# A change to a kernel

A Trainium2 kernel in raw Bass. Each change is traced through the code before it is run; then its result is given, and at the end why.

## The inputs

From the reference program:

~~~python
D_MODEL = 2048
BATCH = 1
SEQ = 512
DEPTH = 2
DEC_BATCH = 8
DEC_SEQ = 4
PAST_LEN = 4096
PAGE_SIZE = 128
PLE_DIM = 256
CONV_W = 4
EPS = 1e-6
N_EVEN = (DEPTH + 1) // 2
N_ODD = DEPTH // 2
DN_HEADS = 8
DN_DK = 128
DN_DV = 128
DN_W = DN_HEADS * DN_DV
DN_QKV = 2 * DN_HEADS * DN_DK + DN_W
DN_CHUNK = 64
GLA_HEADS = 4
GLA_DK = 128
GLA_DV = 256
GLA_KW = GLA_HEADS * GLA_DK
GLA_W = GLA_HEADS * GLA_DV
GLA_RANK = 16
GLA_GATE_NORM = 16.0
GLA_CHUNK = 16
AB_SIZES = (DN_QKV, DN_HEADS, DN_HEADS, DN_W, GLA_KW, GLA_KW, GLA_W, GLA_RANK, GLA_W)
AB_IN = sum(AB_SIZES)
AB_OUT = DN_W + GLA_W
SSD_HEADS = 16
SSD_HEADDIM = 64
SSD_W = SSD_HEADS * SSD_HEADDIM
SSD_GROUPS = 4
SSD_STATE = 64
SSD_XBC = SSD_W + 2 * SSD_GROUPS * SSD_STATE
SSD_CHUNK = 64
LRU_W = 1024
LRU_BLOCKS = 16
LRU_BS = LRU_W // LRU_BLOCKS
LRU_C = 8.0
CD_SIZES = (SSD_W, SSD_XBC, SSD_HEADS, LRU_W, LRU_W)
CD_IN = sum(CD_SIZES)
CD_OUT = SSD_W + LRU_W
kernel_name = 'hybrid_deltanet_gla_ssd_rglru_step'
~~~

The reference program's inputs, by name, type and shape:

~~~text
x_prompt: float32 [1, 512, 2048]
x_sample: float32 [8, 4, 2048]
state_dn: float32 [1, 8, 8, 128, 128]
state_dn_conv: float32 [1, 8, 3, 3072]
state_gla: float32 [1, 8, 4, 128, 256]
state_ssd: float32 [1, 8, 16, 64, 64]
state_ssd_conv: float32 [1, 8, 3, 1536]
state_lru: float32 [1, 8, 1024]
state_lru_conv: float32 [1, 8, 3, 1024]
p_prompt: float32 [2, 1, 512, 256]
p_sample: float32 [2, 8, 4, 256]
norm_g: float32 [2, 2048]
final_norm: float32 [2048]
ab_w_in: float32 [1, 2048, 7200]
dn_conv_w: float32 [1, 4, 3072]
dn_a_log: float32 [1, 8]
dn_dt_bias: float32 [1, 8]
dn_norm: float32 [1, 128]
gla_wa2: float32 [1, 16, 512]
gla_ba: float32 [1, 512]
gla_norm: float32 [1, 256]
ab_w_out: float32 [1, 2048, 2048]
cd_w_in: float32 [1, 2048, 4624]
ssd_conv_w: float32 [1, 4, 1536]
ssd_conv_b: float32 [1, 1536]
ssd_a_log: float32 [1, 16]
ssd_dt_bias: float32 [1, 16]
ssd_d: float32 [1, 16]
ssd_norm: float32 [1, 1024]
lru_conv_w: float32 [1, 4, 1024]
lru_conv_b: float32 [1, 1024]
lru_wa: float32 [1, 16, 64, 64]
lru_ba: float32 [1, 1024]
lru_wx: float32 [1, 16, 64, 64]
lru_bx: float32 [1, 1024]
lru_lambda: float32 [1, 1024]
cd_w_out: float32 [1, 2048, 2048]
ple_w_proj: float32 [2, 256, 2048]
ple_norm: float32 [2, 2048]
ple_w_gate: float32 [2, 2048, 2048]
~~~

## The kernel

This version passes the check below. Parts that the changes do not touch are left out, as marked.

~~~python
from contextlib import ExitStack
import concourse.bass as bass
from concourse import mybir
F32, F32R, BF16, U16 = mybir.dt.float32, mybir.dt.float32r, mybir.dt.bfloat16, mybir.dt.uint16
ALU = mybir.AluOpType
ACT = mybir.ActivationFunctionType
P = 128
D_MODEL, SEQ, NB, LS = 2048, 512, 8, 4
NS = NB * LS
T = SEQ + NS
NT = SEQ // P
KT = D_MODEL // P
# ... lines 13 to 15 left out
GLA_H, GLA_KW, GLA_W, GLA_R = 4, 512, 1024, 16
SSD_H, SSD_W, SSD_G, SSD_N = 16, 1024, 4, 64
SSD_XBC = SSD_W + 2 * SSD_G * SSD_N
LRU_W = 1024
TAPS = 4
HALF = T // 2
D0 = SEQ - HALF
ROW_COLS = 32
CUT = SEQ // 2
WT = slice(SEQ - CUT, SEQ - CUT + T)
AB_BETA, AB_A, AB_Z = DN_QKV, DN_QKV + DN_H, DN_QKV + 2 * DN_H
AB_GQ = AB_Z + DN_W
AB_GK = AB_GQ + GLA_KW
AB_GV = AB_GK + GLA_KW
AB_LR = AB_GV + GLA_W
AB_GZ = AB_LR + GLA_R
CD_XBC = SSD_W
CD_DT = CD_XBC + SSD_XBC
CD_ZL = CD_DT + SSD_H
CD_XL = CD_ZL + LRU_W
def column_tiles():
    tiles = []
    for h in range(DN_H):
        tiles += [("ab", 0, (c + P * h,), "ab", ("dn", h), part)
                  for c, part in ((0, "x"), (DN_W, "x"), (2 * DN_W, "x"), (AB_Z, "z"))]
    tiles.insert(1, ("ab", 0, (AB_BETA, AB_LR), "ab", None, "rows"))
    for h in range(GLA_H):
        tiles += [("ab", 0, (c,), "ab", ("gla", h), part)
                  for c, part in ((AB_GQ + P * h, "x"), (AB_GK + P * h, "x"), (AB_GV + 2 * P * h, "v"),
                                  (AB_GV + 2 * P * h + P, "v"), (AB_GZ + 2 * P * h, "z"), (AB_GZ + 2 * P * h + P, "z"))]
    tiles += [("abo", 0, (P * c,), "out0", None, None) for c in range(KT)]
    tiles += [("gate", 0, (P * c,), "gate0", None, None) for c in range(KT)]
    bc = [("cd", 0, (CD_XBC + SSD_W + P * c,), "cd", ("bc", 0), "x") for c in range(4)]
    tiles += bc[:1] + [("cd", 0, (CD_DT,), "cd", None, "rows")] + bc[1:]
    for p in range(SSD_H // 2):
        tiles += [("cd", 0, (c + P * p,), "cd", ("ssd", p), part) for c, part in ((CD_XBC, "x"), (0, "z"))]
    n = LRU_W // P
    order = [(j, part) for j in range(n - 2) for part in "xz"] + [(j, part) for part in "xz" for j in (n - 2, n - 1)]
    tiles += [("cd", 0, ((CD_XL if part == "x" else CD_ZL) + P * j,), "cd", ("lru", j), part) for j, part in order]
    tiles += [("cdo", 0, (P * c,), "out1", None, None) for c in range(KT)]
    tiles += [("gate", 1, (P * c,), "gate1", None, None) for c in range(KT)]
    return tiles
def dn_groups():
    g = [("ssq", "dn_ln", 1), ("ssk", "dn_ln", 2), ("gbc", "dn_eg", 1), ("bbc", "dn_kb", 1), ("dm", "dn_D", 1),
         ("kk", "dn_at", 1), ("qk", "dn_qkt", 1), ("kt", "dn_kend", 1), ("vt", "dn_bv", 1)]
    for l in range(1, 7):
        g += [(f"x{l}", "dn_x", l), (f"y{l}", "dn_tt", l)]
    return g + [("wk", "dn_nwk", 1), ("u0", "dn_u", 1), ("ys", "y_smp", 1), ("us", "dn_u", 2), ("s0", "dn_s", 1), ("ss", "dn_snew", 1),
                ("u1", "dn_u", 3), ("s1", "dn_s", 2), ("u2", "dn_u", 4), ("s2", "dn_s", 3), ("u3", "dn_u", 5),
                ("s3", "dn_s", 4), ("o", "dn_o1", 1), ("n", "dn_ln", 3)]
def gla_groups(h):
    return ([("lg", "gl_m", 1)] if h == 0 else []) + [("qk", "gl_at", 1)] + [(f"l{l}", "gl_at", l + 2) for l in range(7)] + \
           [("kt", "gl_kend", 1), ("v0", "gl_v", 1), ("v1", "gl_v", 2), ("ys", "y_smp", 1 + DN_H), ("sA", "gl_s", 1), ("o0", "gl_o1", 1),
            ("o1", "gl_o1", 2)] + ([("lgn", "gl_m", 2)] if h + 1 < GLA_H else []) + [("sb0", "gl_snew", 1), ("sb1", "gl_snew", 2), ("n", "gl_ln", 1)]
# ... lines 70 to 76 stand in the diff
PER_UNIT = {"dn_ln": 3, "dn_kb": 2, "dn_x": 6, "dn_tt": 6, "dn_u": 5, "dn_s": 4, "gl_at": 8, "gl_v": 2, "gl_o1": 2,
            "gl_snew": 2, "gl_um": 1, "gl_ed": 7, "gl_E": 7, "gl_qkt": 7, "gl_osq": 2, "sp_D": 2, "bc_b": 2,
            "bc_cb": 4, "tail_copied": 1, "nrm_ln": 1}
UNITS = [("ab_rows", 0)] + [("dn", h) for h in range(DN_H)] + [("gla", h) for h in range(GLA_H)] + [("ab_tail", 0)]
UNITS_CD = [("cd_rows", 0), ("bc", 0)] + [("ssd", p) for p in range(SSD_H // 2)] + \
           [("lru", j) for j in range(LRU_W // P)] + [("cd_tail", 0)]
def group_table():
    order, count = [], {}
    def add(unit, name, reader, value):
        order.append((unit, name, reader, value))
    def once(unit, name, reader):
        count[reader] = count.get(reader, 0) + 1
        add(unit, name, reader, count[reader])
    for t in range(NT + 1):
        if t == NT:
            once(("setup", 0), "pv", "in_copied")
        for i in range(2):
            once(("setup", 0), f"x{t}{i}", "in_copied")
    once(("norm", 0), "n", "nrm_ln")
    once(("setup", 0), "h0", "in_copied")
    once(("setup", 0), "h1", "in_copied")
    for unit in UNITS:
        kind, h = unit
        if kind == "ab_rows":
            once(unit, "rq", "rows_copied")
            once(unit, "c0", "rows_copied")
        if kind == "dn":
            for n, r, i in dn_groups():
                add(unit, n, r, PER_UNIT.get(r, 1) * h + i)
        if kind == "gla":
            for n, r, i in gla_groups(h):
                add(unit, n, r, PER_UNIT.get(r, 1) * h + i)
        if kind == "ab_tail":
            for i in range(3):
                once(unit, f"t{i}", "tail_copied")
    for layer in range(2):
        if layer:
            for unit in UNITS_CD:
                kind, h = unit
                if kind == "cd_rows":
                    once(unit, "rq", "rows_copied")
                    once(unit, "eg", "rows_copied")
                    once(unit, "c0", "rows_copied")
                if kind == "bc":
                    add(unit, "bt", "bc_b", 1)
                    add(unit, "bts", "bc_b", 2)
                    for g in range(4):
                        add(unit, f"cb{g}", "bc_cb", g + 1)
                if kind == "ssd":
                    for n, r, i in ssd_groups(h):
                        add(unit, n, r, h // 2 + 1 if r == "sp_ln" else PER_UNIT.get(r, 1) * h + i)
                if kind == "lru":
                    add(unit, "r", "lr_r", h + 1)
                    add(unit, "i", "lr_i", h + 1)
                if kind == "cd_tail":
                    for i in range(3):
                        once(unit, f"t{i}", "tail_copied")
# ... lines 134 to 169 left out
def trunk(nc, I, O):
    with ExitStack() as ctx:
# ... lines 172 to 179 left out
        QH, NW = KT // 4, 6
        NQ = KT // QH
        w_raw = sb("w_raw", [P, NW, QH, P])
        with nc.sbuf_tensor("w_full", [P, NW, QH, P], F32) as w_full:
            pass
        w_hi, w_lo = sb("w_hi", [P, NW, QH, P], F32R), sb("w_lo", [P, NW, QH, P], F32R)
# ... lines 186 to 238 left out
        for u in UNITS + UNITS_CD:
            if u[0] in ("dn", "gla"):
# ... lines 241 to 254 left out
            return arena[:, T * c:T * (c + 1)]
        def tiles4(ap):
            return ap.rearrange("p (t i) -> p t i", t=NT)
        def bc4(ap):
            return ap.unsqueeze(1).broadcast_to([ap.shape[0], NT, ap.shape[1]])
        def block_at(ap, i, j, w=32):
            return ap[w * i:w * i + w, 0:SEQ].rearrange("p (t c) -> p t c", t=NT)[:, :, w * j:w * j + w]
        def tok(t):
            return (P * t, P) if t < NT else (SEQ, NS)
        TILES = column_tiles()
        GROUPS = group_table()
        NO = {(u, n): i for i, (u, n, _, _) in enumerate(GROUPS)}
        assert len(NO) == len(GROUPS)
        first = {}
        for d, t in enumerate(TILES):
            first.setdefault(t[3], d)
        ROWS = {t[3]: d for d, t in enumerate(TILES) if t[5] == "rows"}
        RAW = {}
        for d, t in enumerate(TILES):
            if t[4]:
                RAW.setdefault((t[4], t[5]), []).append(d)
        DIRECT = {d: i for u in (("dn", 0), ("bc", 0)) for i, d in enumerate(RAW[u, "x"])}
        CD = [("ssd", p) for p in range(SSD_H // 2)] + [("lru", j) for j in range(LRU_W // P)]
        for m, u in enumerate(CD):
            DIRECT[RAW[u, "x"][0]] = 2 * (m % 2)
            DIRECT[RAW[u, "z"][0]] = 2 * (m % 2) + 1
        def raw_tile(u, part="x", i=0):
            at = DIRECT[RAW[u, part][i]]
            return raws[:, T * at:T * at + T]
        def evicted(u, part="x", i=0):
            d = RAW[u, part][i]
            return S[f"dense_read{d % 2}"], d // 2 + 1
        staged = {}
        for units in (UNITS, UNITS_CD):
            tiles = [d for u in units for part in "xvz" for d in RAW.get((u, part), []) if d not in DIRECT]
            for i, d in enumerate(tiles):
                staged[d] = i
        count = [0, 0]
        for d in sorted(staged):
            e = sum(count) % 2
            count[e] += 1
            staged[d] = (staged[d], e, 16 * count[e])
        SL = KT
        NSL = SL * len(TILES)
        phases = ["ab", "out0", "gate0", "cd", "out1", "gate1"]
        ORDER = []
        for d, t in enumerate(TILES):
            if d in (first["out0"], first["out1"]):
                a, b = EARLY
                ORDER += [(d, k) for k in range(a)] + [(d + 1, k) for k in range(b)]
                ORDER += [(d, k) for k in range(a, SL)] + [(d + 1, k) for k in range(b, SL)]
            elif d - 1 not in (first["out0"], first["out1"]):
                ORDER += [(d, k) for k in range(SL)]
        POS = {dk: n for n, dk in enumerate(ORDER)}
        def tile_end(d):
            return POS[d, SL - 1] + 1
        def quarter_end(q):
            return POS[q // NQ, QH * (q % NQ) + QH - 1] + 1
        SPLITS = {}
        for q in range(NQ, NSL // QH):
            SPLITS.setdefault(max(QH * (q - NQ), quarter_end(q - NW) if q >= NW else 0), []).append(q)
        def first_slice(ph):
            return SL * first[ph]
        def end_slice(ph):
            i = phases.index(ph) + 1
            return SL * first[phases[i]] if i < len(phases) else NSL
        def tiles_done(u):
            return SL * (max(RAW[u, "x"]) + 1)
        LAST = (("gla", GLA_H - 1), ("lru", LRU_W // P - 1))
        target, early = {}, {}
        for ph, units, into in (("ab", UNITS, "out0"), ("cd", UNITS_CD, "out1")):
            last = SL * (ROWS[ph] + 1)
            for i, u in enumerate(units):
                nxt = [v for v in units[i + 1:] if (v, "x") in RAW]
                end = tiles_done(nxt[0]) + LEAD[nxt[0][0]](nxt[0][1]) if nxt else first_slice(into) + sum(EARLY)
                if u[0] in ("ab_rows", "cd_rows"):
                    end = last + (28 if u[0] == "ab_rows" else 36)
                mine = [n for (v, n, _, _) in GROUPS if v == u]
                weight = [FILL.get((u, n), FILL.get((u[0], n), 1.0)) for n in mine]
                for j, n in enumerate(mine):
                    target[u, n] = last + int((end - last) * sum(weight[:j + 1]) / sum(weight) + 1e-6)
                target[u, "start"] = last
                if u[0] == "lru":
                    at_r = last + (10 if u[1] == 0 else 3)
                    target[u, "r"], target[u, "i"] = at_r, at_r + 6
                if mine:
                    last = max(last, end)
                target[u, "end"] = last
        mine = [n for (v, n, _, _) in GROUPS if v == LAST[0]]
        for j, n in enumerate(mine):
            here, ahead = (target[LAST[0], m] - first_slice("out0") for m in (n, mine[min(j + 1, len(mine) - 1)]))
            early[LAST[0], n] = (0, max(0, min(KT - 2, ahead + 3, here + SL - 1)))
        def lru_middle(j):
            return (target[("lru", j), "i"] + target[("lru", j + 1), "r"]) // 2
        def x_before_z(j):
            return (("lru", j + 1), "x") in RAW and RAW[("lru", j + 1), "x"] < RAW[("lru", j), "z"]
        def y_source(layer, k):
            if k < KT - 2:
                e = k % Y_BUFS[layer]
                if layer:
                    return extra[:, T * e:T * e + T] if e < 4 else mix[:, T * (e - 4):T * (e - 4) + T]
                if e < 3:
                    return mix[:, T * e:T * e + T]
                return raws[:, T * (e - 3):T * (e - 3) + T] if e < 5 else slot((3, 5, 8)[e - 5])
            return slot(9 + k - (KT - 2)) if layer == 0 else lru_slot(k - 8, 1)
        Y_BUFS, Y_AHEAD, Y_SEMS = (8, 6), (6, 4), 6
        STORES = {"dn": 3, "gla": 3, "ab_tail": 6, "ssd": 2, "lru": 1, "cd_tail": 6}
        stored, total = {}, 0
        for u in UNITS + UNITS_CD:
            stored[u] = total
            n = STORES.get(u[0], 0)
            if u[0] == "ssd" and u[1] % 2 == 0:
                n -= 1
            if u in (LAST[0], ("lru", LRU_W // P - 2), LAST[1]):
                n -= 1
            total += 16 * n
        stored["end"] = total
        loads = {}
        n = 0
        for u in UNITS + UNITS_CD:
            if (u, "x") in RAW and RAW[u, "x"][0] not in DIRECT:
                n += 16
                loads[u] = n
        sloads, n = {}, 0
        for u in UNITS + UNITS_CD:
            if u[0] in ("dn", "gla"):
                n += 16
            if u[0] == "ssd":
                n += 32
            if u[0] == "bc" or u[0] == "lru" and u[1]:
                n += 64
            sloads[u] = n
        smp_of = {}
        for u in UNITS + UNITS_CD:
            if u[0] in ("dn", "bc", "ssd", "lru"):
                smp_of[u] = max(smp_of.values(), default=0) + (2 if u[0] == "bc" else 1)
# ... lines 391 to 407 left out
        def used_columns(q):
            return ROW_COLS if TILES[q // NQ][5] == "rows" else P
# ... lines 410 to 413 left out
        def _(sp):
# ... lines 415 to 421 left out
            for q in range(NQ * len(TILES)):
# ... lines 423 to 425 left out
                name, layer, starts, *_ = TILES[q // NQ]
                if q >= NW:
                    sp.wait_ge(S["lo_ready"], q - NW + 1)
                width = used_columns(q) // len(starts)
                for i, c in enumerate(starts):
                    src = W_DRAM[name][layer, P * QH * (q % NQ):P * QH * (q % NQ + 1), c:c + width]
                    sp.dma_start(w_raw[:, q % NW, :, width * i:width * (i + 1)],
                                 src.rearrange("(k p) n -> p k n", p=P)).then_inc(S[f"w_landed{q % NW}"], 16)
# ... lines 434 to 444 left out
        landed, count = [], [0] * NW
        for q in range(NQ * len(TILES)):
            count[q % NW] += 16 * len(TILES[q // NQ][2])
            landed.append(count[q % NW])
        @block.tensor
        def _(pe):
            at = [0]
            def rows_slice(out, k, r):
                quarter, s = k // QH, k % QH
                x, half = (xh, xl)[s // 2], slice(HALF * (s % 2), HALF * (s % 2 + 1))
                for j in range(QH):
                    mm = pe.matmul(out[32 * j:32 * j + 32, D0 + half.start:D0 + half.stop], w_full[:, r, j, 0:ROW_COLS],
                                   x[:, QH * quarter + j, half].bitcast(F32),
                                   start=(quarter == 0 and s < 2), stop=(quarter == NQ - 1 and s >= 2))
                mm.then_inc(S["slice_done"], 1)
            def dense_slice(n):
                d, k = ORDER[n]
                q = NQ * d + k // QH
                r = q % NW
# ... lines 464 to 468 left out
                if k % QH == 0:
# ... lines 470 to 474 left out
                for i, (w, x) in enumerate(((w_hi, xh), (w_hi, xl), (w_lo, xh))):
                    for half in range(2):
                        mm = pe.matmul(out[:, D0 + HALF * half:D0 + HALF * (half + 1)], w[:, r, k % QH, :],
# ... lines 478 to 480 left out
            def fill(to):
                while at[0] < to:
                    dense_slice(at[0])
                    at[0] += 1
# ... lines 485 to 563 left out
            def gathered_rows(u, d):
                W = group(u, "rq")
# ... lines 566 to 568 left out
            def columns_of_rows(u):
                W = group(u, "c0")
                pe.wait_ge(S["rows_ready"], 1 if u[0] == "ab_rows" else 2)
# ... lines 572 to 584 left out
            def dn(h):
                u = ("dn", h)
# ... lines 587 to 593 left out
                W = group(u, "ssq")
# ... lines 595 to 603 left out
                decay_exponents(u, "dm", h)
                W = group(u, "kk")
                pe.wait_ge(S["dn_kb"], 2 * h + 1)
                blocks128(W, slot(1, w=SEQ + P), kb).then_inc(S["work_ready"], 1)
                W = group(u, "qk")
# ... lines 609 to 629 left out
                W = group(u, "x5")
# ... lines 631 to 712 left out
            def gla(h):
                u = ("gla", h)
# ... lines 715 to 722 left out
                W = group(u, "qk")
# ... lines 724 to 764 left out
            def bc():
                u = ("bc", 0)
                Bt = arena[:, 8 * T:8 * T + 1280].rearrange("p (t n) -> p t n", t=NT + 1)
                W = group(u, "bt")
# ... lines 769 to 784 left out
            def ssd(p):
                u = ("ssd", p)
# ... lines 787 to 804 left out
                W = group(u, "sP")
# ... lines 806 to 868 left out
            def gate(layer):
# ... lines 870 to 879 left out
                for c in range(KT):
                    if layer and c:
                        fill(first_slice("gate1") + SL * c + 12)
                        y_transposes(c - 1)
                    fill(first_slice(f"gate{layer}") + (SL * (c + 1) if c else SL + 12))
                    W = group(u, f"g{c}")
                    if c == 0:
                        _, _, reader, value = GROUPS[NO[u, "p1"]]
                        pe.wait_ge(S[reader], value)
                    pe.wait_ge(S["p_hi"], (KT + 2) * layer + c + 3)
                    pe.wait_ge(S["p_lo"], (KT + 2) * layer + c + 3)
                    for k in range(2):
                        for i, (w, x) in enumerate(((wp_hi, p_hi), (wp_hi, p_lo), (wp_lo, p_hi))):
                            mm = all_tokens(W, w[:, c % 2, k, :], x[:, k, :], start=k + i == 0, stop=k == 1 and i == 2)
                    mm.then_inc(S["work_ready"], 1)
            u = ("setup", 0)
            pe.wait_ge(S["consts_loaded"], 16)
            pe.wait_ge(S["dve_chain"], 1)
            for t in range(NT + 1):
                _, n = tok(t)
                if t == NT:
                    W = group(u, "pv")
                    pe.wait_ge(S["params_loaded"], 16 * len(PARAM_ROWS))
                    for i, rows in enumerate((88, 103, 124)):
                        mm = pe.transpose(W[:, P * i:P * i + rows], cols[0:rows, i, :], ident[0:rows, 0:rows])
                    mm.then_inc(S["work_ready"], 1)
                for i in range(2):
                    W = group(u, f"x{t}{i}")
                    if i == 0:
                        pe.wait_ge(S[f"xy_loaded{t}"], 16 * len(x_parts(t)))
                    for c in range(8):
                        src, c0 = [(src, c0) for src, c0, c1 in x_parts(t) if c0 <= 8 * i + c < c1][0]
                        at_c = P * (8 * i + c - c0)
                        mm = pe.transpose(W[:, P * c:P * c + n], src[0:n, at_c:at_c + P], ident[0:n, 0:n])
                    mm.then_inc(S["work_ready"], 1)
            fill(KH)
            norm(0)
            fill(2 * SL)
            W = group(u, "h0")
            pe.wait_ge(S["params_loaded"], PARAM_DMAS * 16)
            for i in range(24):
                mm = pe.transpose(W[:, 32 * i:32 * i + 24], conv_rows(i), ident[0:24, 0:24])
            mm.then_inc(S["work_ready"], 1)
            W = group(u, "h1")
            for i in range(12):
                pe.transpose(W[:, 24 * i:24 * i + 24], extra[0:24, P * i:P * i + P], ident[0:24, 0:24])
            for i in range(8):
                mm = pe.transpose(W[:, 512 + 32 * i:512 + 32 * i + 32], sbuf[0:32, 1024 + P * i:1024 + P * i + P],
                                  ident[0:32, 0:32])
            mm.then_inc(S["work_ready"], 1)
            pe.wait_ge(S["params_loaded"], PARAM_DMAS * 16)
            for u in UNITS:
                if u[0] == "ab_rows":
                    gathered_rows(u, ROWS["ab"])
                    columns_of_rows(u)
                elif u[0] == "dn":
                    dn(u[1])
                elif u[0] == "gla":
                    gla(u[1])
                else:
                    fill(first_slice("out0") + sum(EARLY) + 6)
                    tail(u, (8, 8, 8), (0, 8, 16), (27, 27, 27))
            fill(first_slice("gate0") + SL + 3)
            norm(1)
            gate(0)
            fill(first_slice("cd") + SL - 1)
            norm(2)
            for u in UNITS_CD:
                if u[0] == "cd_rows":
                    gathered_rows(u, ROWS["cd"])
                    W = group(u, "eg")
                    pe.wait_ge(S["eg_rows"], 2)
                    pe.matmul(W[:, 0:SSD_H * 12], ones[0:SSD_H, :], slot(11)[0:SSD_H, 0:SSD_H * 12], start=True,
                              stop=True).then_inc(S["work_ready"], 1)
                    columns_of_rows(u)
                elif u[0] == "bc":
                    bc()
                elif u[0] == "ssd":
                    ssd(u[1])
                elif u[0] == "lru":
                    lru(u[1])
                else:
                    fill(first_slice("out1") + sum(EARLY) + 6)
                    tail(u, (8, 4, 8), (24, 32, 36), (27, 27, 36))
            fill(first_slice("gate1") + SL + 3)
            norm(3)
            gate(1)
            token_norm()
            y_transposes(KT - 1)
        @block.scalar
        def _(act):
            at, chained, stores, split, loaded = [0], [0], [0], [0, 0], [0, 0]
            def link(ins):
                chained[0] += 1
                ins.then_inc(S["act_chain"], 1)
                act.wait_ge(S["act_chain"], chained[0])
            def split_hi(q):
                act.wait_ge(S[f"w_landed{q % NW}"], landed[q])
                if q >= NW:
                    act.wait_ge(S["slice_done"], quarter_end(q - NW))
                if TILES[q // NQ][5] == "rows":
                    act.copy(w_full[:, q % NW, :, 0:ROW_COLS], w_raw[:, q % NW, :, 0:ROW_COLS]).then_inc(S["hi_ready"], 1)
                    return
                act.copy(w_hi[:, q % NW], w_raw[:, q % NW]).then_inc(S["hi_ready"], 1)
            def store_tile(d):
                stores[0] = d + 1
                if d in staged:
                    i, e, n = staged[d]
                    act.wait_ge(S[f"dense_read{d % 2}"], d // 2 + 1)
                    act.dma_start(uT[i], stage[:, e, :]).then_inc(S[f"stage_stored{e}"], 16)
            def fill(to):
                while at[0] < to:
                    n = at[0]
                    for q in SPLITS.get(n, []):
                        split_hi(q)
                    if n % SL == 3 and stores[0] < n // SL:
                        store_tile(n // SL - 1)
                    at[0] += 1
                if to in (end_slice("ab"), end_slice("cd")) and stores[0] < to // SL:
                    store_tile(to // SL - 1)
            def group(u, name):
                skip(u, name)
                g = NO[u, name]
                act.wait_ge(S["work_ready"], g + 1)
                return psw[g % 2]
            def skip(u, name):
                if (u, name) in early:
                    y_parts(*early[u, name])
                if (u, name) in target:
                    fill(target[u, name])
            def free(u):
                act.wait_ge(S["out_stored"], stored[u])
            def rstd_of(W, out, ready, value, done, ln):
                act.activation(out, W[:, WT], ACT.Ln, bias=cst[:, 0:1], scale=ready).then_inc(ln, 1)
                act.wait_ge(ln, value)
                act.activation(out, out, ACT.Exp, scale=-0.5).then_inc(done, 1)
            def square(i, c, before=None):
                if i % 2:
                    d = first[f"out{i // 2}"] + c
                    act.wait_ge(S[f"dense_read{d % 2}"], d // 2 + 1)
# ... lines 1020 to 1030 left out
            def hi_part(ph, c, y=None):
                if ph:
                    act.wait_ge(S["slice_done"], first_slice(phases[ph]) - SL + c + 1)
# ... lines 1034 to 1038 left out
            def last_tile(ph, square_of):
                base = first_slice(phases[ph]) - SL
# ... lines 1041 to 1047 left out
            def gathered_rows(u, n):
                W = group(u, "rq")
                act.copy(rowlr[:, :], W[:, WT]).then_inc(S["rows_copied"], 1)
                act.wait_ge(S["rows_copied"], n)
            def rows_ab():
# ... lines 1053 to 1056 left out
                gathered_rows(("ab_rows", 0), 1)
                H = slice(0, DN_H)
# ... lines 1059 to 1061 left out
            def rows_tail(nh, n, bias, alog, a, base):
                H = slice(0, nh)
# ... lines 1064 to 1084 left out
            def dn(h):
                u = ("dn", h)
# ... lines 1087 to 1091 left out
                W = group(u, "ssq")
# ... lines 1093 to 1105 left out
                W = group(u, "dm")
# ... lines 1107 to 1147 left out
            def gla(h):
                u = ("gla", h)
# ... lines 1150 to 1159 left out
                skip(u, "qk")
# ... lines 1161 to 1174 left out
                if u == LAST[0]:
                    skip(u, "o0")
# ... lines 1177 to 1189 left out
            def bc():
                u = ("bc", 0)
                fill(target[u, "start"])
                Bt = arena[:, 8 * T:8 * T + 1280].rearrange("p (t n) -> p t n", t=NT + 1)
                fill((target[u, "start"] + target[u, "bt"]) // 2)
                act.wait_ge(S["bc_conv"], 1)
                act.activation(slot(0, 2), slot(0, 2), ACT.Silu).then_inc(S["bc_silu"], 1)
                W = group(u, "bt")
# ... lines 1198 to 1206 left out
            def ssd(p):
                u = ("ssd", p)
# ... lines 1209 to 1222 left out
                for n in ("xt", "sP", "ss"):
# ... lines 1224 to 1237 left out
            def lru(j):
# ... lines 1239 to 1259 left out
                    act.activation(raw_tile(("lru", n), "z"), raw_tile(("lru", n), "z"), ACT.Silu).then_inc(S["cd_z"], 1)
                if u == LAST[1]:
                    gate_of(j - 1)
                    y_parts(1, 6)
                    fill(first_slice("out1") + 2)
# ... lines 1265 to 1362 left out
                act.activation(token_rstd(NT, NS), W[0:NS, NT:NT + 1], ACT.Ln, bias=cst[0:NS, 0:1], scale=1.0 / D_MODEL)\
                   .then_inc(S["nrm_ln"], 1)
                act.wait_ge(S["nrm_ln"], 5)
                act.activation(r, r, ACT.Exp, scale=-0.5)
                act.activation(token_rstd(NT, NS), token_rstd(NT, NS), ACT.Exp, scale=-0.5).then_inc(S["tok_rstd"], 1)
                act.wait_ge(S["tok_rstd"], 1)
                act.wait_ge(S["out_copied"], KT)
                for t in (1, 3):
                    for half in (0, 1):
                        act.mul(y_out(t)[:, 1024 * half:1024 * half + 1024].rearrange("p (c n) -> p c n", c=8),
                                y_tokens(t)[:, 8 * half:8 * half + 8], token_rstd(t, P)).then_inc(S["out_act"], 1)
            act.dma_start(ident[:, :], I["cf"]).then_inc(S["consts_loaded"], 16)
            act.wait_ge(S["dve_chain"], 1)
            act.wait_ge(S["pool_chain"], 1)
            u = ("setup", 0)
            for t in range(NT + 1):
                c0, n = tok(t)
                if t == 3:
                    split_hi(0)
                if t == NT:
                    W = group(u, "pv")
                    act.copy(pv[:, 0:88], W[:, 0:88])
                    act.copy(pv[:, P:P + 103], W[:, P:P + 103])
                    act.copy(pv[:, 2 * P:2 * P + 124], W[:, 2 * P:2 * P + 124]).then_inc(S["in_copied"], 1)
                for i in range(2):
                    W = group(u, f"x{t}{i}")
                    dst = arena[:, :].rearrange("p (c t) -> p c t", c=KT)[:, 8 * i:8 * i + 8, c0:c0 + n]
                    act.copy(dst, W[:, :].rearrange("p (c t) -> p c t", c=8)[:, :, 0:n]).then_inc(S["in_copied"], 1)
            act.wait_ge(S["in_copied"], X_COPIED)
            for c in range(KT):
                if c in (4, 6, 8):
                    split_hi(c // 2 - 1)
                if c == 10:
                    fill(1)
                hi_part(0, c)
            norm(0)
            fill(KH + 1)
            lam = pvc("lru_lambda", 0, 8)
            link(act.activation(small[:, 48:56], lam, ACT.Abs))
            link(act.activation(small[:, 48:56], small[:, 48:56], ACT.Exp, scale=-1.0))
            act.activation(small[:, 48:56], small[:, 48:56], ACT.Ln, bias=cst[:, 1:2]).then_inc(S["rows_act"], 1)
            fill(2 * SL)
            W = group(u, "h0")
            act.copy(hist[:, 0:24, 0:24], W[:, 0:768].rearrange("p (i r) -> p i r", i=24)[:, :, 0:24]).then_inc(S["in_copied"], 1)
            W = group(u, "h1")
            act.copy(hist[:, 24:36, 0:24], W[:, 0:288].rearrange("p (i r) -> p i r", i=12))
            act.copy(hist[:, 36:44, 0:32], W[:, 512:768].rearrange("p (i r) -> p i r", i=8)).then_inc(S["in_copied"], 1)
            for u in UNITS:
                if u[0] == "ab_rows":
                    rows_ab()
                    columns_of_rows(u)
                elif u[0] == "dn":
                    dn(u[1])
                elif u[0] == "gla":
                    gla(u[1])
                else:
                    fill(target[u, "start"])
                    y_parts(0, KT)
                    fill(first_slice("out0") + sum(EARLY) + 6)
                    tail(u, 0)
            out_proj(0)
            fill(first_slice("gate0") + SL)
            norm(1)
            gate(0)
            fill(first_slice("cd") + SL)
            norm(2)
            for u in UNITS_CD:
                if u[0] == "cd_rows":
                    d = ROWS["cd"]
                    fill(SL * (d + 1) + 2)
                    act.wait_ge(S["h_stored"], 128)
                    gathered_rows(u, 3)
                    H = slice(0, SSD_H)
                    rows_tail(SSD_H, 2, small[H, 10:11], small[H, 11:12], rowlr, SL * (d + 1) + 2)
                    act.activation(small[H, 16:20], rowG[H, 0:SEQ].rearrange("p (t i) -> p t i", t=NT)[:, :, P - 1], ACT.Exp)
                    act.activation(small[H, 20:28], rowG[H, SEQ:T].rearrange("p (b i) -> p b i", b=NB)[:, :, LS - 1],
                                   ACT.Exp).then_inc(S["eg_rows"], 1)
                    W = group(u, "eg")
                    act.copy(egt[:, 0:SSD_H * 12], W[:, 0:SSD_H * 12]).then_inc(S["rows_copied"], 1)
                    columns_of_rows(u)
                elif u[0] == "bc":
                    bc()
                elif u[0] == "ssd":
                    ssd(u[1])
                elif u[0] == "lru":
                    lru(u[1])
                else:
                    y_parts(1, KT)
                    fill(first_slice("out1") + sum(EARLY) + 6)
                    tail(u, 3)
            out_proj(1)
            fill(first_slice("gate1") + SL)
            norm(3)
            gate(1)
            token_scales()
        @block.vector
        def _(dve):
            at, chained, evac, split, used = [0], [0], [0], [0, 0], set()
            def go(ins):
                chained[0] += 1
                ins.then_inc(S["dve_chain"], 1)
            def wait_chain():
                dve.wait_ge(S["dve_chain"], chained[0])
            def link(ins):
                go(ins)
                wait_chain()
            def split_lo(q):
                dve.wait_ge(S["hi_ready"], q + 1)
                n, r = used_columns(q), q % NW
                hi = w_full if TILES[q // NQ][5] == "rows" else w_hi.bitcast(F32)
                dve.tensor_tensor(w_lo[:, r, :, 0:n], w_raw[:, r, :, 0:n], hi[:, r, :, 0:n],
                                  ALU.subtract).then_inc(S["lo_ready"], 1)
            def evacuate(d):
                evac[0] = d + 1
                if TILES[d][3] not in ("ab", "cd"):
                    return
                dve.wait_ge(S["slice_done"], tile_end(d))
                dst = rowG[:, :]
                if d in DIRECT:
                    dst = raws[:, T * DIRECT[d]:T * DIRECT[d] + T]
                    u, part = TILES[d][4], TILES[d][5]
                    if u in CD:
                        m = CD.index(u)
                        assert m < 2 or (CD[m - 2], part) in used
                        if part == "x":
                            dve.wait_ge(S["x_read"], max(1, m))
                if d in staged:
                    _, e, n = staged[d]
                    dst = stage[:, e, :]
                    if n > 16:
                        dve.wait_ge(S[f"stage_stored{e}"], n - 16)
                if d in (first["ab"], first["cd"]):
                    dve.wait_ge(S["nrm_rstd"], 1 if d == first["ab"] else 3)
                dve.tensor_tensor(dst, psd[d % 2][:, D0:D0 + T], rstd[:, :], ALU.mult)\
                   .then_inc(S[f"dense_read{d % 2}"], 1)
            def fill(to):
                while at[0] < to:
                    n = at[0]
                    if n % SL == 0 and evac[0] < n // SL:
                        evacuate(n // SL - 1)
                    for q in SPLITS.get(n, []):
                        split_lo(q)
                    at[0] += 1
                if to in (end_slice("ab"), end_slice("cd")) and evac[0] < to // SL:
                    evacuate(to // SL - 1)
            def group(u, name):
                skip(u, name)
# ... lines 1510 to 1527 left out
            def last_tile(ph):
                base = first_slice(phases[ph]) - SL
# ... lines 1530 to 1620 left out
            def rows_g(nh, n, bias, a, base):
                H = slice(0, nh)
# ... lines 1623 to 1635 left out
            def rows_ab():
# ... lines 1637 to 1643 left out
                direct_tile(("dn", 0), 0, lambda i, w: pvc("dn_conv_w", 24 * w + 8 * i), None, S["dn_conv"])
                H = slice(0, DN_H)
# ... lines 1646 to 1658 left out
            def rows_cd():
# ... lines 1660 to 1663 left out
                H = slice(0, SSD_H)
# ... lines 1665 to 1674 left out
                eg = slot(11)[H, 0:SSD_H * 12].rearrange("p (h c) -> p h c", h=SSD_H)
                dve.tensor_tensor(eg, ident[H, 0:SSD_H].unsqueeze(2).broadcast_to([SSD_H, SSD_H, 12]),
# ... lines 1677 to 1681 left out
            def dn(h):
                u = ("dn", h)
# ... lines 1684 to 1697 left out
                for n in ("ssq", "ssk", "gbc"):
# ... lines 1699 to 1707 left out
                skip(u, "dm")
                W = group(u, "kk")
# ... lines 1710 to 1724 left out
                W = group(u, "qk")
# ... lines 1726 to 1749 left out
                W = group(u, "x5")
# ... lines 1751 to 1780 left out
                if ahead:
                    dve.wait_ge(S["u_loaded"], loads["dn", h + 1])
# ... lines 1783 to 1788 left out
                if ahead:
                    dve.wait_ge(S["smp_ready"], smp_of["dn", h + 1])
# ... lines 1791 to 1801 left out
            def gla(h):
                u = ("gla", h)
# ... lines 1804 to 1843 left out
                W = group(u, "qk")
# ... lines 1845 to 1902 left out
            def bc():
                u = ("bc", 0)
# ... lines 1905 to 1916 left out
                for n in ("bt", "bts", "cb0", "cb1", "cb2", "cb3"):
                    skip(u, n)
                link(dve.memset(arena[:, 8000:8000 + P], 0.0))
            def ssd(p):
                u = ("ssd", p)
# ... lines 1922 to 1932 left out
                def conv_x(n):
                    used.add((("ssd", n), "x"))
                    fill(SL * (RAW[("ssd", n), "x"][0] + 1) + 2)
                    dve.wait_ge(*evicted(("ssd", n)))
                    if n > 1:
                        dve.wait_ge(S["sp_y"], n - 1)
                    conv((0,), lambda i, w: pvc("ssd_conv_w", 12 * w + n), lambda i: pvc("ssd_conv_b", n),
                         lambda i: ssd_x(n), smp_of["ssd", n], S["sp_conv"], src=2 * (n % 2))
# ... lines 1941 to 1959 left out
                W = group(u, "sP")
                eg = egt[hp, 24 * p:24 * p + 24].rearrange("p (h c) -> p h c", h=2)
                for t in range(NT):
                    a = SS[hp, P * t:P * t + P].rearrange("p (h e) -> p h e", h=2)
                    b = SS[hp, P * t + P:P * t + 2 * P].rearrange("p (h e) -> p h e", h=2)
                    link(dve.tensor_tensor(b, a, eg[:, :, t:t + 1].broadcast_to([SSD_N, 2, SSD_N]), ALU.mult))
# ... lines 1966 to 2002 left out
            def lru(j):
# ... lines 2004 to 2045 left out
                    dve.tensor_tensor(lru_slot(n, 1), lru_slot(n, 6), raw_tile(("lru", n), "z"), ALU.mult).then_inc(S["lr_y"], 1)
                    used.add((("lru", n), "z"))
                if u == LAST[1]:
                    gated(j - 1)
                    y_parts(1, 6)
                    fill(first_slice("out1") + 2)
# ... lines 2052 to 2061 left out
            def out_proj(layer):
# ... lines 2063 to 2074 left out
                fill(first_slice(f"gate{layer}"))
# ... lines 2076 to 2174 left out
            for u in UNITS:
                if u[0] == "ab_rows":
# ... lines 2177 to 2179 left out
                elif u[0] == "dn":
                    dn(u[1])
                elif u[0] == "gla":
                    gla(u[1])
# ... lines 2184 to 2187 left out
            for u in UNITS_CD:
                if u[0] == "cd_rows":
                    rows_cd()
                    skip(u, "eg")
                    skip(u, "c0")
                elif u[0] == "bc":
                    bc()
                elif u[0] == "ssd":
                    ssd(u[1])
# ... lines 2197 to 2204 left out
        def _(pool):
# ... lines 2206 to 2210 left out
            def load_raws(u, part="x"):
                tiles = RAW[u, part]
                n, at = len(tiles), sum(len(RAW.get((u, p), [])) for p in "xvz"["xvz".index(part)::-1][1:])
# ... lines 2214 to 2220 left out
            def sample_rows(u, n, tile, src=0):
# ... lines 2222 to 2224 left out
                for i in range(n):
# ... lines 2226 to 2231 left out
                    if i == n - 1 or u[0] == "bc" and i == 1:
# ... lines 2233 to 2235 left out
                for i in range(n):
                    x = raws[:, T * (src + i):T * (src + i) + T]
                    if tile(i) < 36:
                        tails(x, tile(i), 1 if u[0] in ("bc", "ssd") and i == n - 1 else 0)
# ... lines 2240 to 2324 left out
            def dn(h):
                u = ("dn", h)
# ... lines 2327 to 2338 left out
                if h + 1 < DN_H:
                    load_raws(("dn", h + 1))
                    sample_rows(("dn", h + 1), 3, lambda i: 8 * i + h + 1)
                else:
                    load_raws(("gla", 0))
# ... lines 2344 to 2350 left out
            def gla(h):
                u = ("gla", h)
# ... lines 2353 to 2364 left out
                if h + 1 < GLA_H:
                    load_raws(("gla", h + 1))
# ... lines 2367 to 2374 left out
            def ssd(p):
                u = ("ssd", p)
# ... lines 2377 to 2400 left out
                if p + 1 < SSD_H // 2:
                    sample_rows(("ssd", p + 1), 1, lambda i: 24 + p + 1, src=2 * ((p + 1) % 2))
# ... lines 2403 to 2407 left out
                for i in range(2):
                    eg = egt[hp, 12 * (2 * p + i) + 4:12 * (2 * p + i) + 12].unsqueeze(2).broadcast_to([SSD_N, NB, SSD_N])
                    ins = pool.tensor_tensor(Sn[:, :, i, :], Sin[:, :, i, :], eg, ALU.mult)
# ... lines 2411 to 2432 left out
            def lru(j):
                u = ("lru", j)
                nxt = ("lru", j + 1)
                if j + 1 < LRU_W // P:
                    pool.wait_ge(S["lr_conv"], j + 1)
                    sample_rows(nxt, 1, lambda i: 36 + j + 1, src=2 * ((j + 1) % 2))
# ... lines 2439 to 2448 left out
            for u in UNITS:
                if u[0] == "dn":
                    dn(u[1])
                elif u[0] == "gla":
                    gla(u[1])
# ... lines 2454 to 2468 left out
            for u in UNITS_CD:
                if u[0] == "bc":
                    pool.wait_ge(S["gate_done"], KT)
                    sample_rows(u, 4, lambda i: 32 + i)
                elif u[0] == "ssd":
# ... lines 2474 to 2476 left out
                    ssd(u[1])
                elif u[0] == "lru":
                    lru(u[1])
                elif u[0] == "cd_tail":
# ... lines 2481 to 2486 left out
                    l0 = 2048
                    pool.dma_start(O["lruc_p"][0, 0], raws[0:3, l0:l0 + LRU_W]).then_inc(S["out_stored"], 16)
                    pool.dma_start(O["lruc_s"][0].rearrange("b r c -> (b r) c"), raws[3:27, l0:l0 + LRU_W])\
                        .then_inc(S["out_stored"], 16)
                    pool.dma_start(O["lru_p"][0], raws[27:28, l0:l0 + LRU_W]).then_inc(S["out_stored"], 16)
                    pool.dma_start(O["lru_s"][0], raws[28:36, l0:l0 + LRU_W]).then_inc(S["out_stored"], 16)
            pool.wait_ge(S["out_stored"], stored["end"])
# ... lines 2494 to 2514 left out
def _constants():
# ... lines 2516 to 2519 left out
    for l in range(7):
        s = 1 << l
        lower.append((i // (2 * s) == j // (2 * s)) & (i % (2 * s) >= s) & (j % (2 * s) < s))
# ... lines 2523 to 2553 left out
~~~

## The check

Each version is built for the chip and then run in the instruction-level simulator with its race detector on. The run must end, and the outputs must be finite and agree with the reference within bounds. A version can fail by a data race, a semaphore race, a deadlock, NaN or inf, wrong values, a read of memory that it has not written, or a refusal by the build. The simulator fills memory that was never written with NaN and refuses most reads of bytes that still belong to an earlier tile. The race detector takes semaphore waits and drains, with what follows from them, as order. Queue order serves between TensorE's matmuls and transposes, except in the row-tile case below; on another engine it does not order a compute instruction's write after an earlier compute instruction's read, whatever the distance. It also counts as data races, when nothing orders them, two engines on one PSUM bank and 32-partition quadrant, reads included; two matmuls from different row tiles of one tiling mode into one bank and quadrant; and two Pool instructions in which different Q7 cores both read or both write the same 16 partitions, the cores being counted from each operand's start partition. A wait on an engine's compute instruction covers its earlier compute instructions. Most reads of SBUF or PSUM bytes last written under another tensor's name are refused, padding included.

## Change 1, to the kernel above

~~~diff
--- before.py
+++ after.py
@@ -70,7 +70,7 @@
 def ssd_groups(p):
     return [("dmA", "sp_D", 1), ("dmB", "sp_D", 2), ("ebc", "sp_ebc", 1), ("xt", "sp_v", 1), ("sP", "sp_s", 1),
             ("ss", "sp_snew", 1), ("ys", "y_smp", 1 + DN_H + GLA_H), ("i", "sp_i", 1), ("o", "sp_o", 1)] + ([("n", "sp_ln", 1)] if p % 2 else [])
-FILL = {("ab_rows", "rq"): 0.15, ("cd_rows", "rq"): 0.5, ("cd_rows", "eg"): 5.0, (("dn", 0), "ssq"): 11.0, ("bc", "bt"): 4.0, ("dn", "ssq"): 8.0, ("dn", "o"): 3.0, ("dn", "dm"): 1.8, ("dn", "kk"): 2.0, ("dn", "x1"): 1.5, ("dn", "x3"): 1.3, ("dn", "x5"): 1.6, ("gla", "l0"): 2.0, ("gla", "o0"): 2.0, ("gla", "o1"): 1.5, ("gla", "qk"): 2.0, ("ssd", "i"): 1.5, ("ssd", "sP"): 1.5, ("ssd", "n"): 1.3, ("lru", "i"): 1.1}
+FILL = {("ab_rows", "rq"): 0.15, ("cd_rows", "rq"): 0.5, ("cd_rows", "eg"): 5.0, (("dn", 0), "ssq"): 11.0, ("bc", "bt"): 4.0, ("dn", "ssq"): 8.0, ("dn", "o"): 3.0, ("dn", "dm"): 1.8, ("dn", "kk"): 2.0, ("dn", "x1"): 1.5, ("dn", "x3"): 1.3, ("dn", "x5"): 1.6, ("gla", "l0"): 2.0, ("gla", "o0"): 2.0, ("gla", "o1"): 1.5, ("gla", "qk"): 2.0, ("ssd", "i"): 1.5, ("ssd", "sP"): 1.5, ("ssd", "n"): 2.3, ("lru", "i"): 1.1}
 LEAD = {"dn": lambda h: 36 - 2 * max(0, h - 1), "gla": lambda h: (34, 28, 24, 20)[h], "bc": lambda _: 4,
         "ssd": lambda p: 30 - 2 * p, "lru": lambda j: (16, 14, 13, 12, 11, 10, 10, 10)[j]}
 EARLY = (14, 8)
~~~

### Trace

1. The diff has one hunk with one changed entry: `FILL[("ssd", "n")]` goes from 1.3 to 2.3. It adds no buffer, bank, semaphore, shape or instruction. It feeds only `weight`, hence `target[u, n]`, which sets where dense slices, splits and evacuations fall among the unit's groups.

2. Which units change? `ssd_groups(p)` adds `n` only `if p % 2`, so p = 1, 3, 5, 7. The weights are 1, 1, 1, 1, 1.5 (sP), 1, 1, 1.5 (i), 1, n. Their sum goes from 11.3 to 12.3. For the last group the ratio stays 1, so `end`, and every later unit's `last`, is unchanged.

3. Targets as offsets from `last`. For p = 1, 3, 5, `end - last` = 32 - 2 = 30.
Before: 2, 5, 7, 10, 14, 17, 19, 23, 26, 30.
After: 2, 4, 7, 9, 13, 15, 18, 21, 24, 30.
For p = 7 the next unit is lru 0 with LEAD 16 and the start is at lead 16, so the span is 32.
Before: 2, 5, 8, 11, 15, 18, 21, 25, 28, 32.
After: 2, 5, 7, 10, 14, 16, 19, 23, 26, 32.
Every target stays or moves down, so slices run later in program order. The sequence remains nondecreasing.

4. Can `GROUPS` numbering or `work_ready` values shift? `group_table` does not read `FILL`. The `psw[g % 2]` alternation and reader values stay, so the semaphore counts hold.

5. Does an evacuation overwrite a raw buffer too early? `assert m < 2 or (CD[m - 2], part) in used` is checked while DVE emits code. With lower targets an evacuation comes no earlier relative to `used.add`. The assert cannot newly fail here, and `x_read` with `max(1, m)` stays before the x write. Write-after-read distance only grows.

6. Can less filling starve a wait? `conv_x(n)` does `fill(SL * (RAW[("ssd", n), "x"][0] + 1) + 2)` and waits on `evicted`. In unit p the tile x(p+1) ends at offset 32 - (30 - 2p) = 2 + 2p, namely 4, 8, 12 for p = 1, 3, 5. DVE there evacuates that tile and runs `split_lo` at that same offset, because quarter q is split at n = 4q - 16. That needs `hi_ready`, so ACT must have filled beyond the offset: a target of at least 5, 9, 13.

7. Middle and extreme trips. For p = 6 (unchanged) the need is 15; its targets are 3, 6, 9, 12, 16, so only sP or later supplies it. A conv placed alike in all units therefore cannot depend on a group before sP. After the change, p = 5 has sP = 13 against a need of 13: `while at[0] < 13` reaches n = 12, and PE has done 13 slices, above tile end 12. For p = 3, sP = 13 against 9; for p = 1, 13 against 5. The p = 5 case is met exactly, with no slack. The position of the `conv_x(p+1)` call is in left-out lines.

8. ACT's split in turn waits `slice_done >= quarter_end(q - NW)`, which is 4q - 20 = n - 4. At offset 12 for p = 5 that is slice 8, and PE passes xt at 9 and sP at 13. PE slice n uses a quarter split at about n - 16, so a lag of one or two slices leaves the splits far ahead.

9. Is p = 7 a trap? The lru 0 x tile ends at offset 16, and DVE at that boundary needs ACT at 17. The ss target falls from 18 to 16, below 17, while ys gives 19. If the lru 0 conv stood between sP and ss, and ss depended on it, a cycle could form. Its call is left out. The printed `at_r = last + (10 if u[1] == 0 else 3)` gives lru 0 more room before its first group, which fits a conv done at or near its own start, when all engines are at offset 32. No printed line shows the dangerous placement.

10. z tiles: z(p) ends at offset 2p - 14, which is 0 for p = 7, and dmA at 2 still evacuates it. z(p+1) ends at 18 + 2p: 20, 24, 28. For p = 6 it ends at 30 and needs 31, beyond that unit's end, so a uniformly placed consumer cannot depend on it inside unit p. The drop of o to 24 at p = 3 therefore closes.

11. PSUM: psd reuse and psw reuse keep their `dense_read` and reader waits, wherever the slices fall.

12. Weighing: addresses, counts and values stay the same, leaving only a cycle as a risk. The riskiest place is p = 5, where sP at 13 just includes the split at offset 12; `while at[0] < to` closes it. The unseen lru 0 conv remains a residual chance of deadlock. The forecast is a pass.

Verdict before the run: it passes the check (chance of passing: 80 in 100).

### Result

The version deadlocked.

~~~text
DeadlockException: Deadlock detected!
simulate(): machine quiescent with 9 timeline(s) still parked — deadlock:
  Core 0: DVE waits for PL, PL waits for DVE.
  Core 0: DVE is stuck at I-29298 (TensorTensor, kernel.py:1974): s_sp_gs (Sem218) is 7 and must be >= 8. PL I-31234 (TensorTensor, kernel.py:2410) would add 1, but comes 4 instructions after I-31227, where PL is stuck.
  Core 0: PL is stuck at I-31227 (TensorCopy, kernel.py:2230): s_dense_read0 (Sem109) is 55 and must be >= 56. DVE I-29301 (TensorTensor, kernel.py:1496) would add 1, but comes 2 instructions after I-29298, where DVE is stuck; 23 more instructions would add to it.
  Core 0: ACT is stuck at I-24675 (Activation, kernel.py:1234): s_sp_y (Sem222) is 7 and must be >= 8. DVE I-29318 (TensorTensor, kernel.py:1987) would add 1, but comes 12 instructions after I-29298, where DVE is stuck.
  Core 0: PE is stuck at I-16838 (EventSemaphore, just before kernel.py:820): s_sp_snew (Sem219) is 7 and must be >= 8. DVE I-29298 (TensorTensor, kernel.py:1974) would add 1, but DVE is stuck at it.
  Core 0: SP is stuck at I-966 (DMACopy, kernel.py:432): s_lo_ready (Sem107) is 448 and must be >= 449. DVE I-29303 (TensorTensor, kernel.py:1473) would add 1, but comes 3 instructions after I-29298, where DVE is stuck; 183 more instructions would add to it.
~~~

## Trying a fix

Step 9 saw `ss` fall below 17 at p = 7 but suspected only the conv. DVE awaits `s_sp_gs` 8; Pool must first finish the `sample_rows` copies for lru 0, stuck at `dense_read0` 56. That count belongs to tile 110, lru 0's x tile; its call in Pool's `ssd(7)` is likely in left-out lines. Unit 7 starts at 1744 + 16 = 1760, and tile 110 ends at 1776, offset 16. `fill(16)` stops before that evacuation; `fill(17)` includes it. Weight 2.3 puts `ss` at int(32 * 6.5 / 12.3) = 16, formerly 18. The repair must give at least 17 there. A key for `("ssd", 7)` takes precedence over `("ssd", "n")`; weight 2.2 gives int(208 / 12.2) = 17. Units 1, 3 and 5 keep 2.3: their `ss` at 15 exceeds 5, 9 and 13.

~~~diff
--- before.py
+++ after.py
@@ -71,5 +71,5 @@
     return [("dmA", "sp_D", 1), ("dmB", "sp_D", 2), ("ebc", "sp_ebc", 1), ("xt", "sp_v", 1), ("sP", "sp_s", 1),
             ("ss", "sp_snew", 1), ("ys", "y_smp", 1 + DN_H + GLA_H), ("i", "sp_i", 1), ("o", "sp_o", 1)] + ([("n", "sp_ln", 1)] if p % 2 else [])
-FILL = {("ab_rows", "rq"): 0.15, ("cd_rows", "rq"): 0.5, ("cd_rows", "eg"): 5.0, (("dn", 0), "ssq"): 11.0, ("bc", "bt"): 4.0, ("dn", "ssq"): 8.0, ("dn", "o"): 3.0, ("dn", "dm"): 1.8, ("dn", "kk"): 2.0, ("dn", "x1"): 1.5, ("dn", "x3"): 1.3, ("dn", "x5"): 1.6, ("gla", "l0"): 2.0, ("gla", "o0"): 2.0, ("gla", "o1"): 1.5, ("gla", "qk"): 2.0, ("ssd", "i"): 1.5, ("ssd", "sP"): 1.5, ("ssd", "n"): 2.3, ("lru", "i"): 1.1}
+FILL = {("ab_rows", "rq"): 0.15, ("cd_rows", "rq"): 0.5, ("cd_rows", "eg"): 5.0, (("dn", 0), "ssq"): 11.0, ("bc", "bt"): 4.0, ("dn", "ssq"): 8.0, ("dn", "o"): 3.0, ("dn", "dm"): 1.8, ("dn", "kk"): 2.0, ("dn", "x1"): 1.5, ("dn", "x3"): 1.3, ("dn", "x5"): 1.6, ("gla", "l0"): 2.0, ("gla", "o0"): 2.0, ("gla", "o1"): 1.5, ("gla", "qk"): 2.0, ("ssd", "i"): 1.5, ("ssd", "sP"): 1.5, ("ssd", "n"): 2.3, (("ssd", 7), "n"): 2.2, ("lru", "i"): 1.1}
 LEAD = {"dn": lambda h: 36 - 2 * max(0, h - 1), "gla": lambda h: (34, 28, 24, 20)[h], "bc": lambda _: 4,
         "ssd": lambda p: 30 - 2 * p, "lru": lambda j: (16, 14, 13, 12, 11, 10, 10, 10)[j]}
~~~

With `ss` at 17, DVE evacuates tile 110 before its wait for `s_sp_gs` 8, so Pool can proceed. No split or evacuation falls at offset 17, so DVE meets the same work there as with the old 18. ACT includes the split at 16, and PE has the tile's slices. The other unit 7 targets stay at the failing version's values. The split at 20 now follows `ys`, leaving a small risk in left-out lines; a pass is likely. Chance of passing: 88 in 100.

The patched version passed the check.

The run confirms that an `ss` target of 17 in unit `("ssd", 7)` removes the deadlock; the patched version was not run on a chip. The patch cures the fault by restoring the eviction's order. It gives up 0.1 of the new weight in that unit, and 17 just meets the bound. Raising `ss` there to 1.5 would keep 2.3: int(32 * 7 / 12.8) = 17; no run tested that.

## Why change 1 failed

The deciding rule, from the code and the message, is that a queue cannot reach an increment that stands behind its own unmet wait. For a tile of `ab` or `cd`, DVE raises `dense_read` in `evacuate`, which `fill` calls as it passes the tile's end. A target that does not go beyond that end therefore leaves the eviction behind the waits that DVE meets before a larger `fill`. Before the change the larger `ss` target protected these lines; no semaphore made the order safe. A chip would hang too: the Trainium skill on debugging hangs names unsatisfiable semaphore waits as a cause. Not run on a chip.

The trace in hindsight. Step 9 had the arithmetic: "The ss target falls from 18 to 16, below 17, while ys gives 19". It then closed the case through `at_r`, which places groups of the lru unit and says nothing about work done inside `ssd(7)`. It also looked only for a conv, where the consumer is Pool.

Pool's printed `lru(j)` calls `sample_rows` only for `nxt = ("lru", j + 1)`, so the rows of lru 0 have to be fetched elsewhere, likely earlier. Pool's `ssd(p)` fetches the next unit's rows with `sample_rows(("ssd", p + 1), ...)` before the `Sn` multiply. The group table ties "ss" to `sp_snew`. Together these point to DVE needing Pool's product near "ss", behind a fetch of the next unit's x tile. The message confirms it: Pool's stuck copy at line 2230, in `sample_rows`, stands four instructions before the `Sn` multiply at line 2410. The call for lru 0 and DVE's wait at line 1974 stand in left-out lines.

Step 5 tested only for an eviction that comes too early, although lower targets make it late. Step 12 then ranked p = 5 as riskiest: there "ss" is 15 against a need of 13, whereas p = 7 has 16 against 17.

To carry over. When a weight change lowers fill targets, compare each new target with every tile end it used to cross, and follow all engines that wait on that tile's eviction, including the prefetch for the next kind of unit.
